# A change to a kernel

A Trainium2 kernel in raw Bass. Each change is traced through the code before it is run; then its result is given, and at the end why.

## The inputs

From the reference program:

~~~python
D_MODEL = 1024
BATCH = 1
SEQ = 1024
DEPTH = 2
CHUNK = 64
N_EVEN = (DEPTH + 1) // 2
N_ODD = DEPTH // 2
RMS_EPS = 1e-6
L2_EPS = 1e-6
F32 = jnp.float32
BRANCH_WIDTH = D_MODEL // 2
MIX_WIDTH = 2 * BRANCH_WIDTH
GDN_HEAD_DIM = 128
GDN_HEADS = BRANCH_WIDTH // GDN_HEAD_DIM
GDN_CONV = 4
SWA_HEAD_DIM = 64
SWA_Q_HEADS = BRANCH_WIDTH // SWA_HEAD_DIM
SWA_KV_HEADS = SWA_Q_HEADS // 4
SWA_KV_WIDTH = SWA_KV_HEADS * SWA_HEAD_DIM
SWA_WINDOW = 128
SWA_WINDOW_CHUNKS = SWA_WINDOW // CHUNK
REL_BUCKETS = 32
REL_MAX_DIST = SWA_WINDOW
S5_GROUP = 16
S5_GROUPS = BRANCH_WIDTH // S5_GROUP
S5_STATE = 64
RWKV_HEAD_DIM = 64
RWKV_HEADS = BRANCH_WIDTH // RWKV_HEAD_DIM
RWKV_DECAY_LORA = 64
RWKV_A_LORA = 64
RWKV_GN_EPS = 64e-5
RWKV_SHIFT_WIDTH = 3 * BRANCH_WIDTH + RWKV_DECAY_LORA + RWKV_A_LORA
EVEN_SIZES = (3 * BRANCH_WIDTH, GDN_HEADS, GDN_HEADS, BRANCH_WIDTH, BRANCH_WIDTH, SWA_KV_WIDTH, SWA_KV_WIDTH, BRANCH_WIDTH)
EVEN_COLS = sum(EVEN_SIZES)
~~~

The reference program's inputs, by name, type and shape:

~~~text
x: float32 [1, 1024, 1024]
even_norm: float32 [1, 1024]
even_w_in: float32 [1, 1024, 3336]
gdn_conv_w: float32 [1, 4, 1536]
gdn_a_log: float32 [1, 4]
gdn_dt_bias: float32 [1, 4]
gdn_out_norm: float32 [1, 128]
swa_q_norm: float32 [1, 64]
swa_k_norm: float32 [1, 64]
swa_sinks: float32 [1, 8]
even_w_out: float32 [1, 1024, 1024]
rel_bias: float32 [32, 8]
odd_norm: float32 [1, 1024]
odd_w_in: float32 [1, 1024, 3200]
s5_lambda_re: float32 [1, 32, 64]
s5_lambda_im: float32 [1, 32, 64]
s5_log_step: float32 [1, 32]
s5_b_re: float32 [1, 32, 64, 16]
s5_b_im: float32 [1, 32, 64, 16]
s5_c_re: float32 [1, 32, 16, 64]
s5_c_im: float32 [1, 32, 16, 64]
s5_d: float32 [1, 512]
s5_w_glu: float32 [1, 512, 1024]
rwkv_mu: float32 [1, 1664]
rwkv_w0: float32 [1, 512]
rwkv_w2: float32 [1, 64, 512]
rwkv_a0: float32 [1, 512]
rwkv_a2: float32 [1, 64, 512]
rwkv_k_k: float32 [1, 512]
rwkv_k_a: float32 [1, 512]
rwkv_r_k: float32 [1, 8, 64]
rwkv_ln_w: float32 [1, 512]
rwkv_ln_b: float32 [1, 512]
odd_w_out: float32 [1, 1024, 1024]
~~~

## The kernel

This version passes the check below. Parts that the changes do not touch are left out, as marked.

~~~python
from contextlib import ExitStack
import math
import numpy as np
import concourse.bass as bass
from concourse import mybir
F32 = mybir.dt.float32
F32R = mybir.dt.float32r
I32 = mybir.dt.int32
ALU = mybir.AluOpType
ACT = mybir.ActivationFunctionType
AX = mybir.AxisListType.X
D, T, P = 1024, 1024, 128
KT = D // P
NT = T // P
W = D // 2
WB = W // P
HG = 4
# ... lines 18 to 54 left out
    for at, n, scale, eps in ((0, 8, 1, 64 * RMS_EPS), (8, 2, 1 / 64, RMS_EPS), (10, 4, 128, 128 * L2_EPS), (14, 4, 1, L2_EPS)):
# ... lines 56 to 62 left out
class Core:
    def __init__(self, nc, ctx):
        self.nc, self.ctx = nc, ctx
        self.taken = []
        self.output_stored = [nc.alloc_semaphore(name=f"output_stored{i}") for i in range(3)]
        ctx.enter_context(nc.allow_non_contiguous_dma(reason="per-channel vectors"))
        self.base = -(-nc.sbuf_base // 64) * 64
# ... lines 70 to 72 left out
    def sem(self, name, kept=False):
        handle = self.nc.alloc_semaphore(name=name)
        if not kept:
            self.taken.append(handle)
        return handle
# ... lines 78 to 95 left out
    def at(self, col, shape, rows=(0, P)):
# ... lines 97 to 106 left out
A_MISC = 3200
A_BIG = 4224
A_F = [20608 + 4096 * i for i in range(7)]
A_T = 49280
# ... lines 111 to 115 left out
        self.eng, self.sem, self.n = eng, sem, 0
# ... lines 117 to 127 left out
def norm_transpose(co, tag, src, gain, ahead, first=None, kept=None, stored=()):
# ... lines 129 to 141 left out
    gained, summed, squared, rooted, inverted, scaled, turned, gained_x, high, low_even, low_odd, one_hot = (
# ... lines 143 to 245 left out
def project_ahead(co, tag, w, blocks, small=None):
    co.weights_in = [co.sem(f"{tag}_w{i}") for i in range(3)]
    co.small_in = co.sem(f"{tag}_small_in")
# ... lines 249 to 271 left out
def side_by_side(co, *programs):
    of = lambda name: [program[name] for program in programs if name in program]
    with co.nc.Block() as block:
        @block.sync
        def _(sp):
            in_turn(sp, *of("sync"))
        @block.tensor
        def _(pe):
            in_turn(pe, *of("tensor"))
        @block.gpsimd
        def _(pool):
            in_turn(pool, *of("gpsimd"))
        @block.scalar
        def _(act):
            in_turn(act, *of("scalar"))
        @block.vector
        def _(dve):
            in_turn(dve, *of("vector"))
    for program in programs:
        co.release(program.get("old", ()))
# ... lines 292 to 298 left out
def project(co, tag, w, blocks, conv_w=None, small=None, mu=None, also=None, beside=None, glu=None):
# ... lines 300 to 339 left out
    co.u_spilled, co.finished, co.small_out = spilled, finished, small_out
    co.convolved = convolved
    tmp_of = lambda n: tmp[0 if n in glu_no else post_no.get(n, 0) % 2]
    with nc.Block() as block:
# ... lines 344 to 503 left out
        def _(dve):
# ... lines 505 to 514 left out
            for n, (col, kind, dst) in enumerate(blocks):
# ... lines 516 to 524 left out
                if kind == "conv":
# ... lines 526 to 528 left out
                    nc.vector.scalar_tensor_tensor(dst, x[:, 1:1 + T], cw[:, c, 0:1], dst, ALU.mult, ALU.add).then_inc(convolved, 1)
# ... lines 530 to 545 left out
def norm_blocks(co, tag, items, params, fetch=(), ahead=(), late=None):
    nc = co.nc
    old = co.old_sems() if late is not None else []
    R, Q = 32, T // 4
    sq = [co.at(A_T + 1024 * i, (T,)) for i in range(3)]
    rows = co.at(A_T + 2048, (Q,))
    high, low = co.row_parts
    scale, eps = (co.at(A_CST + C_PARAM + 2 * params + i, (1,)) for i in range(2))
    first_row = np.cumsum([0] + [P // item[1] for item in items]).tolist()
# ... lines 555 to 557 left out
    N = len(items)
    paired, squared, summed, rooted, inverted, high_r, low_r, spread, normed, gated, fetched = (co.sem(f"{tag}_{x}") for x in (
# ... lines 560 to 563 left out
    with nc.Block() as block:
        if fetch or ahead:
            @block.sync
            def _(sp):
                for dst, src, sem in ahead:
                    sp.dma_start(dst, src).then_inc(sem, 16)
                if late is not None:
                    sp.dma_start(*late).then_inc(late_in, 16)
                for dst, src in fetch:
                    sp.dma_start(dst, src).then_inc(fetched, 16)
                if fetch:
                    sp.wait_ge(fetched, 16 * len(fetch))
        @block.scalar
        def _(act):
            for n, item in enumerate(items):
# ... lines 579 to 582 left out
                nc.scalar.activation(sq[n % 3], item[0], ACT.Square).then_inc(squared, 1)
            act.wait_ge(summed, N)
            nc.scalar.activation(rows, co.ps[:, 0, 0:Q], ACT.Sqrt, bias=eps, scale=scale).then_inc(rooted, 1)
            act.wait_ge(inverted, 1)
            for q, (_, of) in enumerate(quarters):
                nc.scalar.activation(high[:, of], rows, ACT.Copy, scale=own_quarter[:, q:q + 1]).then_inc(high_r, 1)
        @block.gpsimd
        def _(pool):
            for n in gates:
                pool.wait_ge(squared, n + 1)
                nc.gpsimd.tensor_tensor(items[n][0], items[n][0], items[n][3], ALU.mult).then_inc(gated, 1)
            co.clear(pool, old)
        @block.tensor
        def _(pe):
            for n, item in enumerate(items):
                pe.wait_ge(squared, n + 1)
# ... lines 599 to 603 left out
            pe.wait_ge(low_r, 4)
            for n, item in enumerate(items):
                if n >= 3:
                    pe.wait_ge(normed, n - 2)
# ... lines 608 to 615 left out
        def _(dve):
            nc.vector.tensor_copy(pairs.rearrange("p i (m c) -> p (i m) c", c=64), bc(co.at(A_CST + C_ROW, (10,)), 64)).then_inc(paired, 1)
            dve.wait_ge(rooted, 1)
            nc.vector.reciprocal(rows, rows).then_inc(inverted, 1)
            dve.wait_ge(inverted, 1)
            for q, (_, of) in enumerate(quarters):
                dve.wait_ge(high_r, q + 1)
                nc.vector.scalar_tensor_tensor(low[:, of], rows, own_quarter[:, q:q + 1], high[:, of].bitcast(F32), ALU.mult, ALU.subtract).then_inc(low_r, 1)
            for n, (x, group, gain, gate) in enumerate(items):
                dve.wait_ge(spread, n + 1)
                if gate is not None:
                    dve.wait_ge(gated, gates.index(n) + 1)
                v = x.rearrange("p (h t) -> p h t", h=2)
                nc.vector.scalar_tensor_tensor(v, v, gain, co.ps[:, 2 + 2 * (n % 3):4 + 2 * (n % 3), :], ALU.mult, ALU.mult).then_inc(normed, 1)
# ... lines 630 to 632 left out
def diagonal_blocks(nc, dst, store, first, b):
    rows = slice(32 * b, 32 * b + 32)
    return nc.scalar.activation(dst[rows, first:first + 4, :], store[rows, first:first + 4, 32 * b:32 * b + 32], ACT.Copy)
def invert(co, tag, store, at, first_bank=0, four=False, pace=lambda t: t, paces={}, ready=None, free=None):
# ... lines 637 to 648 left out
    cleared, chain, x_ready, v_ready, zeroed, x_placed, v_placed, y_made, y_out, z_made, x10_out, z_out, yy_made, yy_out, zz_made, zz_out = (
        co.sem(f"{tag}_{x}") for x in ("cleared", "chain", "x_ready", "v_ready", "zeroed", "x_placed", "v_placed", "y_made", "y_out", "z_made",
                                       "x10_out", "z_out", "yy_made", "yy_out", "zz_made", "zz_out"))
    pace_of = lambda name: paces.get(name, pace)
    def gpsimd(pool):
        step = pace_of("gpsimd")
        yield step(0)
        if free is not None:
            pool.wait_ge(*free)
        nc.gpsimd.memset(v, 0.0).then_inc(cleared, 1)
        pool.wait_ge(cleared, 1)
        nc.gpsimd.memset(strided(v, 0, (B + 1, B)), 1.0).then_inc(cleared, 1)
        yield step(35)
        pool.wait_ge(v_ready, 1)
        nc.gpsimd.memset(x11[0:32, :, 32:64], 0.0).then_inc(zeroed, 1)
    def vector(dve):
# ... lines 665 to 668 left out
        if ready is not None:
            dve.wait_ge(*ready)
        link(nc.vector.transpose(strided(ub, 0, (1, B), (B, B)), strided(dc, 0, (1, B), (B, M))))
        dve.wait_ge(cleared, 2)
# ... lines 673 to 799 left out
    return dict(gpsimd=gpsimd, vector=vector, scalar=scalar, tensor=tensor, finished=finished)
# ... lines 801 to 815 left out
def gdn_front(co, a_log, dt_bias):
    nc = co.nc
    k = co.at(A_F[1], (HG, T))
    N, Q, ROW = NT * HG, T // 4, 14
# ... lines 820 to 828 left out
    rows = co.at(A_F[3] + 3072, (Q,))
# ... lines 830 to 839 left out
    loaded, on_act, on_dve, on_pe, squared, summed, rooted, inverted, high_r, low_r, spread, normed, cumulated, products, decayed, n_made, clipped, sliced, dch = (
        co.sem(f"gdf_{x}") for x in ("loaded", "on_act", "on_dve", "on_pe", "squared", "summed", "rooted", "inverted", "high_r", "low_r", "spread", "normed",
                                     "cumulated", "products", "decayed", "n_made", "clipped", "sliced", "dch"))
    co.n_sliced, co.n_made = sliced, n_made
# ... lines 844 to 847 left out
    def scalar(act):
        def square(n):
# ... lines 850 to 852 left out
            nc.scalar.activation(sq[n % 3], k[:, n, :], ACT.Square).then_inc(squared, 1)
# ... lines 854 to 876 left out
        nc.scalar.activation(rows, co.ps[:, 4, 0:Q], ACT.Sqrt, bias=eps, scale=scale).then_inc(rooted, 1)
        yield 7
        act.wait_ge(inverted, 1)
        for q, (_, of) in enumerate(quarters):
            nc.scalar.activation(high[:, of], rows, ACT.Copy, scale=own_quarter[:, q:q + 1]).then_inc(high_r, 1)
# ... lines 882 to 900 left out
    def tensor(pe):
        for n in range(HG):
            yield n + 2
            pe.wait_ge(squared, n + 1)
# ... lines 905 to 909 left out
        nc.tensor.matmul(co.ps[:, 5, 0:N], upper, g, start=True, stop=True).then_inc(on_pe, 1)
        nc.tensor.matmul(co.ps[:, 6, 0:N], co.at(A_CST + C_ONE, (P,)), g, start=True, stop=True).then_inc(on_pe, 1)
        for n in range(HG):
            yield 8 + n // 2
            if n == 0:
                pe.wait_ge(low_r, 4)
                pe.wait_ge(on_dve, 4)
            if n >= 2:
                pe.wait_ge(normed, n - 1)
# ... lines 919 to 924 left out
        for c in range(NT):
            yield 10 + 0.5 * c
            ct = slice(c * P, (c + 1) * P)
            if c == 0:
                pe.wait_ge(normed, HG)
# ... lines 930 to 940 left out
    def vector(dve):
# ... lines 942 to 953 left out
        nc.vector.reciprocal(rows, rows).then_inc(inverted, 1)
# ... lines 955 to 962 left out
        nc.vector.tensor_tensor(t1, egl, gc, ALU.subtract).then_inc(on_dve, 1)
        for q, (_, of) in enumerate(quarters):
            dve.wait_ge(high_r, q + 1)
            nc.vector.scalar_tensor_tensor(low[:, of], rows, own_quarter[:, q:q + 1], high[:, of].bitcast(F32), ALU.mult, ALU.subtract).then_inc(low_r, 1)
        for n in range(HG):
# ... lines 968 to 970 left out
            nc.vector.tensor_tensor(v, v, co.ps[:, 4 + 2 * (n % 2):6 + 2 * (n % 2), :], ALU.mult).then_inc(normed, 1)
# ... lines 972 to 980 left out
    return dict(sync=sync, scalar=scalar, tensor=tensor, vector=vector)
# ... lines 982 to 1000 left out
    def gpsimd(pool):
        yield -9
        nc.gpsimd.memset(S, 0.0).then_inc(zeroed, 1)
        for c in range(NT):
            ct = slice(c * P, (c + 1) * P)
            yield 10 * c - 6
            pool.wait_ge(decayed, c + 1)
            nc.gpsimd.tensor_tensor(decay[c % 2], decay[c % 2], incl, ALU.mult).then_inc(masked, 1)
            yield 10 * c - 3
            pool.wait_ge(grown, c + 1)
            pool.wait_ge(products, c + 1)
            nc.gpsimd.tensor_tensor(q[:, :, ct], q[:, :, ct], grow[c % 2], ALU.mult).then_inc(q_scaled, 1)
# ... lines 1013 to 1126 left out
    return dict(gpsimd=gpsimd, tensor=tensor, vector=vector, scalar=scalar)
# ... lines 1128 to 1132 left out
    co.skew = nc.dram_tensor("bias_by_query", (heads, 64 * 192), F32, kind="Internal").ap()
# ... lines 1134 to 1158 left out
    return dict(sync=sync, tensor=tensor, vector=vector)
# ... lines 1160 to 1165 left out
def swa_attend(co, sinks, zb, ahead):
    nc = co.nc
    kd, vw, bias, bias0 = swa_views(co)
    kb, vbp = co.at(A_BIG + 1088, (T,)), co.at(A_BIG, (T + 64,))
# ... lines 1170 to 1174 left out
    pt = [co.at(A_BIG + 13440 + 1024 * i, (C * WB, P)) for i in range(2)]
# ... lines 1176 to 1179 left out
    scored, added, maxed, inverted, powered, normed, turned, pt_out, mixed, gated, dch = (
        co.sem(f"swa_{x}") for x in ("scored", "added", "maxed", "inverted", "powered", "normed", "turned", "pt_out", "mixed", "gated", "dch"))
# ... lines 1182 to 1194 left out
        for to, src, sem in ahead:
            sp.dma_start(to, src).then_inc(sem, 16)
    def gpsimd(pool):
        yield -10
        nc.gpsimd.memset(vbp[:, 0:64], 0.0).then_inc(padded, 1)
        nc.gpsimd.memset(kd[:, :, 0:64], 0.0).then_inc(padded, 1)
        for n in range(steps):
            yield 10 * n + 2
            pool.wait_ge(inverted, n + 1)
            nc.gpsimd.tensor_tensor(sc[n % 3], sc[n % 3], bc(sm[n % 3], P), ALU.mult).then_inc(normed, 1)
    def tensor(pe):
# ... lines 1206 to 1210 left out
        for n in range(-1, steps + 1):
            if n >= 1:
                yield 10 * n + 1
                if n >= 3:
                    pe.wait_ge(gated, n - 2)
# ... lines 1216 to 1223 left out
                last.then_inc(mixed, 1)
            if n + 1 < steps:
# ... lines 1226 to 1235 left out
                for c in range(C):
                    for b in range(WB):
                        m = C * (n + 1) + c
                        for h in range(2):
                            own = slice(64 * h, 64 * h + 64)
# ... lines 1241 to 1243 left out
            if 0 <= n < steps:
                yield 10 * n + 6
                pe.wait_ge(normed, n + 1)
# ... lines 1247 to 1251 left out
    def vector(dve):
# ... lines 1253 to 1263 left out
        for n in range(-1, steps + 1):
            if n >= 1:
                yield 10 * n + 1
                dve.wait_ge(mixed, n)
                z = zb[:, :, C * 64 * (n - 1):C * 64 * n].rearrange("p b (c t) -> p b c t", c=C)
                nc.vector.tensor_tensor(z, z, co.ps[:, 6 + (n - 1) % 2, :].rearrange("p (c b t) -> p b c t", b=WB, c=C), ALU.mult).then_inc(gated, 1)
# ... lines 1270 to 1292 left out
    def scalar(act):
# ... lines 1294 to 1299 left out
        for n in range(-1, steps):
# ... lines 1301 to 1306 left out
                    nc.scalar.activation(sc[i][:, m, :], sc[i][:, m, :], ACT.Exp, bias=nm[i][:, m:m + 1], accum_out=sm[i][:, m:m + 1]).then_inc(powered, 1)
            if n >= 0:
                yield 10 * n + 7
                if n >= 2:
                    act.wait_ge(mixed, n - 1)
                for c in range(C):
# ... lines 1313 to 1320 stand in the diff
    here = A_F[4]
    sq = [co.at(here + 1024 * i, (T,)) for i in range(N)]
    high, low = (co.rounded(f"eo_rows_{n}", here + 2048 + 1024 * i, (T,)) for i, n in enumerate(("hi", "lo")))
    rows = co.at(here, (Q,))
    scale, eps = (co.at(A_CST + C_PARAM + 2 + i, (1,)) for i in range(2))
    own_quarter = co.at(A_CST + C_QUARTER, (4,))
# ... lines 1327 to 1333 stand in the diff
            nc.scalar.activation(sq[n], x[n], ACT.Square).then_inc(squared, 1)
        yield 8
        act.wait_ge(summed, N)
        nc.scalar.activation(rows, co.ps[:, 6, 0:Q], ACT.Sqrt, bias=eps, scale=scale).then_inc(rooted, 1)
        yield 11
# ... lines 1339 to 1349 stand in the diff
            pe.wait_ge(squared, n + 1)
# ... lines 1351 to 1359 stand in the diff
                hs = slice(512 * h, 512 * h + 512)
                spreader = co.hot_r[:, n:n + 1].to_broadcast([P, P])
# ... lines 1362 to 1367 stand in the diff
        yield 11
        dve.wait_ge(inverted, 1)
# ... lines 1370 to 1375 stand in the diff
            for h in range(2):
# ... lines 1377 to 1394 stand in the diff
    to = keep or [rr[t % 3] for t in range(NT)]
    junk = co.at(A_F[5] + 3072, (D,))
    ss, sd, rs = (co.at(A_MISC + 8 + 8 * i, (NT,)) for i in range(3))
# ... lines 1398 to 1409 stand in the diff
        for k in range(3, KT):
            sp.wait_ge(low_w, k - 2)
            sp.dma_start(wr[k % 3], w[w_rows[k], :]).then_inc(loaded[k % 3], 16)
        for t in range(NT):
            sp.wait_ge(added, t + 1)
            sp.dma_start(dst[t * P:(t + 1) * P, :], to[t]).then_inc(stored[t % 3], 16)
            if t + 3 < NT:
                if not keep:
                    sp.wait_ge(stored[t % 3], 16 * (t // 3 + 1))
                sp.dma_start(rr[t % 3], res[(t + 3) * P:(t + 4) * P, :]).then_inc(resin[t % 3], 16)
        if not keep:
            for i in range(3):
                sp.wait_ge(stored[i], 16 * len(range(i, NT, 3)))
# ... lines 1423 to 1432 stand in the diff
        if keep:
            yield base + 40
            for t in range(NT - 1):
                act.wait_ge(added, t + 1)
                if t:
                    act.wait_ge(summed, t)
# ... lines 1439 to 1449 stand in the diff
            for h in range(2):
                hs = slice(h * 512, (h + 1) * 512)
                last = three_passes(nc, co.ps[:, 2 * (t % 4) + h, :], (mh[k][:, ts_], ml[k][:, ts_]), (wh[:, k, hs], wl[:, k, hs]), k == 0, k == KT - 1)
            if k == KT - 1:
                last.then_inc(multiplied, 1)
# ... lines 1455 to 1466 stand in the diff
            pe.wait_ge(added, t - 3)
            for k in range(KT):
                products(t, k)
# ... lines 1470 to 1475 stand in the diff
        for t in range(NT):
            dve.wait_ge(multiplied, t + 1)
            dve.wait_ge(resin[t % 3], 16 * (t // 3 + 1))
            nc.vector.tensor_tensor(to[t], rr[t % 3], co.ps[:, 2 * (t % 4):2 * (t % 4) + 2, :].rearrange("p b n -> p (b n)"), ALU.add).then_inc(added, 1)
            if keep and t < NT - 1:
                dve.wait_ge(summed, t + 1)
# ... lines 1482 to 1488 stand in the diff
    co.xt = [co.rounded(f"xt_{n}", A_BIG + 8192 * i, (KT, T)) for i, n in enumerate(("hi", "lo"))]
    co.w_parts = [[co.rounded(f"w_{n}{i}", A_F[5] + 3072 + 2048 * m + 1024 * i, (KT, P)) for i in range(2)] for m, n in enumerate(("hi", "lo"))]
    co.small_parts = [co.rounded(f"wsmall_{n}", A_MISC + 704 + 64 * i, (KT, 8)) for i, n in enumerate(("hi", "lo"))]
    co.row_parts = [co.rounded(f"rows_{n}", A_T + 1024 * i, (T,)) for i, n in enumerate(("hi", "lo"))]
    co.row_parts_big = [co.rounded(f"rows_big_{n}", A_BIG + 1024 * i, (T,)) for i, n in enumerate(("hi", "lo"))]
    co.two_pairs_r = co.rounded("two_pairs", A_T + 3632, (2, P))
    co.hot_r = co.rounded("one_hot", A_MISC + 832, (32,))
    co.pairs_r = co.rounded("pairs", A_T + 3072, (5, P))
    co.eps_at = {RMS_EPS: A_MISC + 568, GN_EPS: A_MISC + 569, 128 * L2_EPS: A_MISC + 570, 64 * RMS_EPS: A_MISC + 571}
# ... lines 1498 to 1502 left out
def even_layer(co, a, cst, x, dst):
    nc = co.nc
    q, k, v, qb = ([co.at(A_F[i] + T * b, (T,)) for b in range(WB)] for i in range(4))
    za, zb = ([co.at(A_F[i] + T * b, (T,)) for b in range(WB)] for i in (5, 6))
    kb, vb = co.at(A_BIG + 1088, (T,)), co.at(A_BIG + 64, (T,))
# ... lines 1508 to 1510 left out
    zg = nc.dram_tensor("even_gates", (2 * WB, P, T), F32, kind="Internal").ap()
    blocks += [(EVEN["za"] + P * b, "gate", zg[b]) for b in range(WB)]
    blocks += [(EVEN["zb"] + P * b, "gate", zg[WB + b]) for b in range(WB)]
    kvb = nc.dram_tensor("even_keys", (2, P, T), F32, kind="Internal").ap()
# ... lines 1515 to 1517 left out
    qn, kn, on = (co.at(A_MISC + 560 + i, (1,)) for i in range(3))
    col = lambda ap: ap.rearrange("(p o) -> p o", o=1)
    gains_in = co.sem("gains_in")
    gains = [(qn[0:64], col(a["swa_q_norm"][0]), gains_in), (qn[64:128], col(a["swa_q_norm"][0]), gains_in),
             (kn[0:64], col(a["swa_k_norm"][0]), gains_in), (kn[64:128], col(a["swa_k_norm"][0]), gains_in),
             (on, col(a["gdn_out_norm"][0]), gains_in)]
    norm_transpose(co, "en", x, a["even_norm"][0], project_ahead(co, "ep", a["even_w_in"][0], blocks, small) + gains, first=cst)
    project(co, "ep", a["even_w_in"][0], blocks, conv_w=a["gdn_conv_w"][0], small=small, also=(gains_in, 16 * len(gains)),
            beside=together(bias_beside(co, a["rel_bias"], s5_early(co, a)), gdn_front(co, a["gdn_a_log"][0], a["gdn_dt_bias"][0]), gdn_invert(co)))
    norm_blocks(co, "eq", [(x_, 64, qn, None) for x_ in qb] + [(kb, 64, kn, None)] + [(x_, 128, 1.0, None) for x_ in q], 0, late=(kb, kvb[0]),
                fetch=[(vb, kvb[1])] + [(zb[b], zg[WB + b]) for b in range(WB)] + [(za[b], zg[b]) for b in range(WB)])
    w_in = [co.sem(f"eout_w{k}", kept=True) for k in range(3)]
    w_ahead = [(co.at(A_F[3] + 1024 * k, (D,)), a["even_w_out"][0][W + k * P:W + (k + 1) * P, :], sem) for k, sem in enumerate(w_in)]
# ... lines 1531 to 1539 stand in the diff
TWO_PI = 2 * math.pi
TP1 = 6.28125
TP2 = float(np.float32(np.floor((TWO_PI - TP1) * 2 ** 21) / 2 ** 21))
TP3 = TWO_PI - TP1 - TP2
MAGIC = 12582912.0
def complex_product(nc, link, out, x, y, t):
    tt = nc.vector.tensor_tensor
    tt(t[0], x[0], y[0], ALU.mult)
    link(tt(t[1], x[1], y[1], ALU.mult))
    link(tt(out[0], t[0], t[1], ALU.subtract))
# ... lines 1550 to 1563 left out
        self.before = [[whole[:, 0:2, :], whole[:, 2:4, :]], half]
# ... lines 1565 to 1581 left out
def s5_early(co, a):
    s = co.s5 = S5(co)
    co.s5_loaded, co.b_in, co.d_in = (co.sem(f"s5_{x}", kept=True) for x in ("loaded", "b_in", "d_in"))
# ... lines 1585 to 1598 left out
    co.c_in = co.sem("s5_c_in")
    return [(co.s5.cnat[i][:, :, d, :], a[f"s5_c_{name}"][0].rearrange("g c p -> (g c) p").rearrange("(n q) p -> q n p", q=P), co.c_in)
            for i, name in enumerate(("re", "im")) for d in range(2)]
def s5_beside(co, a, u5, y5, ahead):
# ... lines 1603 to 1608 left out
    co.r7_loads = 16 * len(ahead)
# ... lines 1610 to 1614 left out
    co.r7_loaded = ahead_in
    wide = lambda x, n: x.rearrange("p a (o c) -> p a o c", o=1).to_broadcast([P, NPAIR, n, SCH])
    deep = lambda x, n: x.rearrange("p a (k o) -> p a k o", o=1).to_broadcast([P, NPAIR, n, SCH])
    def sync(sp):
# ... lines 1619 to 1640 left out
        for dst, src in ahead:
            sp.dma_start(dst, src).then_inc(ahead_in, 16)
        yield 29
        sp.wait_ge(ahead_in, 16 * len(ahead))
    def gpsimd(pool):
        yield 4
        pool.wait_ge(ck_made, 1)
        for t in s.toep:
            nc.gpsimd.memset(t, 0.0).then_inc(zeroed, 1)
# ... lines 1650 to 1717 left out
    def tensor(pe):
# ... lines 1719 to 1731 left out
        def kernels(b):
# ... lines 1733 to 1739 left out
            for m in range(4):
                for g in range(2):
                    at, rows = 4 * b + m, slice(64 * g, 64 * g + 64)
# ... lines 1743 to 1755 left out
        def outputs(b):
# ... lines 1757 to 1765 left out
            for g in range(2):
                rows = slice(64 * g, 64 * g + 64)
# ... lines 1768 to 1799 left out
    def vector(dve):
# ... lines 1801 to 1862 left out
        for at, powers in ((4, (1, 2, 4)), (5, (8, 16)), (6, (32,)), (7, (64,))):
# ... lines 1864 to 1876 left out
        def scan(b):
# ... lines 1878 to 1886 left out
            for m in range(4):
                keep = mag8[:, 4 * b + m:4 * b + m + 1].to_broadcast([P, P])
# ... lines 1889 to 1916 left out
        def low_of(b):
            dve.wait_ge(high, b + 1)
            tt(s.y_low[b], s.y[b], s.y_high[b].bitcast(F32), ALU.subtract).then_inc(low, 1)
# ... lines 1920 to 1942 left out
    return dict(sync=sync, gpsimd=gpsimd, scalar=scalar, tensor=tensor, vector=vector), dict(x=(s.y_high, s.y_low), low=low)
# ... lines 1944 to 1972 left out
def clearing(co, at=-2, done=None):
    old = co.old_sems() if done is None else co.done_sems(*done)
    def gpsimd(pool):
        yield at
        co.clear(pool, old)
    return dict(gpsimd=gpsimd, old=old)
def beside_preparation(d):
    return dict(
# ... lines 1981 to 1983 left out
        vector=dict(start=0, scan=(d, d + 6), centre=(d + 2, d + 8), keys=(d + 4, d + 10), root=d + 12, low=d + 13.5, decay=(d + 15, d + 18.5), normal=(d + 16.5, d + 17.5),
                    second=(d + 22, d + 25), late=(d + 23.5, d + 26.5), kept=lambda c: d + 30.5 + c))
BESIDE_GLU = dict(
# ... lines 1987 to 1989 left out
    vector=dict(start=24, scan=(24.75, 25.5), centre=(25, 25.5), keys=(25, 25.5), root=25.75, low=26, decay=(26, 27), normal=(26.75, 26.75),
                second=(27, 27.5), late=(27, 27.5), kept=lambda c: 29))
def r7_prepare(co, x, paces):
# ... lines 1993 to 1995 left out
    (started, halved, made, v_placed, tanhed, rated, mixed, kk_raw, squared, summed, rooted, inverted, high_r, low_r, spread, normed, paired, centred, shifted,
     e0_out, e2_out, e1_out, formed, bonus, bout, b_rated, used, zeroed, pairs_made, kept, sliced, dch) = (co.sem(f"r7p{half}_{y}") for y in (
# ... lines 1998 to 2006 left out
    rows = co.at(A_T + 3336, (Q,))
# ... lines 2008 to 2013 left out
    def tensor(pe):
        at = paces["tensor"]
# ... lines 2016 to 2033 left out
        for j in range(2):
            pe.wait_ge(squared, j + 1)
# ... lines 2036 to 2049 left out
        pe.wait_ge(low_r, 4)
# ... lines 2051 to 2058 left out
        for c in range(NT):
# ... lines 2060 to 2063 left out
            if half and 1 <= c <= 2:
                pe.wait_ge(normed, c)
            if not half and c == 0:
                pe.wait_ge(normed, 2)
            if c >= (3 if half else 2):
                pe.wait_ge(kept, c - 2 if half else c - 1)
# ... lines 2070 to 2073 left out
    def scalar(act):
        at = paces["scalar"]
# ... lines 2076 to 2082 left out
        for j in range(2):
# ... lines 2084 to 2090 left out
            nc.scalar.activation(x.b[:, j, :], x.b[:, j, :], ACT.Copy, bias=0.5, scale=0.5).then_inc(mixed, 1)
            act.wait_ge(mixed, 2 * j + 1)
            nc.scalar.activation(x.late[j], x.b[:, j, :], ACT.Identity, bias=c_("omka", j), scale=c_("k_a", j)).then_inc(mixed, 1)
            nc.scalar.activation(x.kk[:, j, :], x.k[:, j, :], ACT.Copy, scale=c_("k_k", j)).then_inc(kk_raw, 1)
            nc.scalar.activation(sq[j], x.k[:, j, :], ACT.Square, scale=c_("k_k", j)).then_inc(squared, 1)
        yield at["root"]
        act.wait_ge(summed, 2)
        nc.scalar.activation(rows, banks(sums_at)[:, 0, 0:Q], ACT.Sqrt, bias=eps, scale=scale).then_inc(rooted, 1)
        for j in range(2):
            if j:
                yield at["high"]
                act.wait_ge(inverted, 1)
                for q, (_, of) in enumerate(quarters):
                    nc.scalar.activation(high[:, of], rows, ACT.Copy, scale=own_quarter[:, q:q + 1]).then_inc(high_r, 1)
# ... lines 2105 to 2112 left out
        for c0, c1 in ((0, 3), (3, 6), (6, 8)):
            yield at["slices"](c1)
            act.wait_ge(kept, c1)
# ... lines 2116 to 2118 left out
    def gpsimd(pool):
        at = paces["gpsimd"]
        for j in range(2):
            yield at["shift"][j]
            pool.wait_ge(centred, j + 1)
            pool.wait_ge(bonus, j + 1)
            nc.gpsimd.tensor_tensor(x.late[j], x.centred[j], x.lw[j], ALU.subtract).then_inc(shifted, 1)
        for j in range(2):
            yield at["rate"][j]
            pool.wait_ge(normed, j + 1)
            nc.gpsimd.tensor_tensor(x.b[:, j, :], x.b[:, j, :], x.kk[:, j, :], ALU.mult).then_inc(b_rated, 1)
        yield at["zero"]
        if half == 0:
            pool.wait_ge(spread, 2)
            pool.wait_ge(centred, 2)
            nc.gpsimd.memset(x.n_st, 0.0).then_inc(zeroed, 1)
        else:
            pool.wait_ge(used, 4)
            nc.gpsimd.memset(x.n_st, 0.0).then_inc(zeroed, 1)
            pool.wait_ge(used, 8)
            for ring in x.ring:
                nc.gpsimd.memset(ring, 0.0).then_inc(zeroed, 1)
    def vector(dve):
        link = Chain(dve, dch)
        tt, ts = nc.vector.tensor_tensor, nc.vector.tensor_scalar
        at = paces["vector"]
# ... lines 2145 to 2154 left out
        for j in range(2):
# ... lines 2156 to 2163 left out
            tt(v3(x.centred[j]), g, g[:, :, P // 2 - 1:P // 2].to_broadcast([P, NT, P]), ALU.subtract).then_inc(centred, 1)
            yield at["keys"][j]
            dve.wait_ge(kk_raw, j + 1)
            dve.wait_ge(squared, j + 1)
            dve.wait_ge(mixed, 2 * j + 2)
# ... lines 2169 to 2180 left out
        def normal(j):
            dve.wait_ge(spread, j + 1)
            v = x.kk[:, j, :].rearrange("p (h t) -> p h t", h=2)
            tt(v, v, banks(spread_at[j]), ALU.mult).then_inc(normed, 1)
        yield at["root"]
        dve.wait_ge(rooted, 1)
        nc.vector.reciprocal(rows, rows).then_inc(inverted, 1)
# ... lines 2188 to 2190 left out
        for q, (_, of) in enumerate(quarters):
            dve.wait_ge(high_r, q + 1)
            nc.vector.scalar_tensor_tensor(low[:, of], rows, own_quarter[:, q:q + 1], high[:, of].bitcast(F32), ALU.mult, ALU.subtract).then_inc(low_r, 1)
# ... lines 2194 to 2209 left out
        for c in range(NT):
# ... lines 2211 to 2214 left out
            nc.vector.copy_predicated(x.n_st[:, 4 * c:4 * c + 4, :].rearrange("p (j a) t -> p a j t", a=2),
                                      strict.rearrange("p (a j t) -> p a j t", a=1, j=1).to_broadcast([P, 2, 2, P]),
                                      banks(c)[:, :, 0:2 * P].rearrange("p a (j t) -> p a j t", j=2)).then_inc(kept, 1)
    return dict(tensor=tensor, scalar=scalar, gpsimd=gpsimd, vector=vector)
def r7_state(co, x):
# ... lines 2220 to 2225 left out
    zeroed, turned, tok_out, pairs_made, kept, rs, r_out, solved, sa_out, ys, y_out, grown, added, updated = (
        co.sem(f"r7s{half}_{y}") for y in ("zeroed", "turned", "tok_out", "pairs_made", "kept", "rs", "r_out", "solved", "sa_out", "ys", "y_out", "grown", "added", "updated"))
# ... lines 2228 to 2231 left out
    def gpsimd(pool):
        yield -1
        nc.gpsimd.memset(S, 0.0).then_inc(zeroed, 1)
    def tensor(pe):
# ... lines 2236 to 2246 left out
        def pairs(c, j):
            ct = slice(c * P, (c + 1) * P)
            if c or j:
                pe.wait_ge(kept, 4 * c + 2 * j)
            for i, (key, query) in enumerate(((x.b, x.r), (x.k, x.kk), (x.k, x.r))):
                for a, rows in enumerate(halves):
                    last = nc.tensor.matmul(scores(2 * j + a)[:, i * P:(i + 1) * P], key[rows, j, ct], query[rows, j, ct], start=True, stop=True)
# ... lines 2254 to 2265 left out
        for c in range(NT):
            ct = slice(c * P, (c + 1) * P)
# ... lines 2268 to 2270 left out
            pe.wait_ge(kept, 4 * c + 4)
# ... lines 2272 to 2310 left out
    def vector(dve):
        def keep(c, j):
            if c >= 2:
                dve.wait_ge(ys, c - 1)
            for h in (2 * j, 2 * j + 1):
                dve.wait_ge(pairs_made, 4 * c + h + 1)
                nc.vector.copy_predicated(x.ring[c % 2][:, h, :, :], mask, scores(h).rearrange("p (s t) -> p s t", s=3)).then_inc(kept, 1)
        yield -1
        keep(0, 0)
        keep(0, 1)
        for c in range(NT):
# ... lines 2322 to 2326 left out
            if c + 1 < NT:
                yield 10 * c + 3
                keep(c + 1, 0)
                yield 10 * c + 6
                keep(c + 1, 1)
# ... lines 2332 to 2362 left out
    return dict(gpsimd=gpsimd, tensor=tensor, vector=vector, scalar=scalar)
def gates_of(co, gates):
# ... lines 2365 to 2372 left out
    co.gates_in = gates_in
    return dict(sync=sync)
def r7_finish(co, x, gated, at, first_bank, pace):
    nc = co.nc
    half = x.half
    y = x.kk.rearrange("p j (g v) -> p (j g) v", v=64)
    sq = co.at(at, (32, 64))
    yt = [co.at(at + 2048 + 1024 * j, (T,)) for j in range(2)]
    mean, var, rs = (co.at(A_MISC + 680 + 32 * i, (32,)) for i in range(3))
# ... lines 2382 to 2388 stand in the diff
        link(nc.vector.tensor_reduce(mean, y, AX, ALU.add))
        link(nc.vector.tensor_scalar(mean, mean, 1.0 / 64, None, ALU.mult))
        yield pace(2)
        link(nc.vector.tensor_tensor(y, y, bc(mean, 64), ALU.subtract))
        yield pace(4)
        link(nc.vector.tensor_tensor(sq, y, y, ALU.mult))
# ... lines 2395 to 2399 left out
        nc.vector.tensor_tensor(y, y, bc(rs, 64), ALU.mult).then_inc(normed, 1)
        for j in range(2):
            yield pace(13 + 4 * j)
            dve.wait_ge(mapped, j + 1)
            link(nc.vector.tensor_tensor(yt[j], yt[j], x.bon[:, j, :], ALU.add))
            yield pace(14 + 4 * j)
            if gated is not None:
                dve.wait_ge(*gated)
            nc.vector.tensor_tensor(x.r[:, j, :], x.zd[:, j, :], yt[j], ALU.mult).then_inc(done, 1)
    def scalar(act):
# ... lines 2410 to 2412 left out
        for j in range(2):
            yield pace(12.4 + 4 * j)
            act.wait_ge(turned, j + 1)
            nc.scalar.activation(yt[j], co.ps[:, first_bank:first_bank + 2, :].rearrange("p h t -> p (h t)"), ACT.Identity, bias=c_("ln_b", j), scale=c_("ln_w", j)).then_inc(mapped, 1)
    def tensor(pe):
        for j in range(2):
            yield pace(10 + 5 * j)
            pe.wait_ge(normed, 1)
            if j:
                pe.wait_ge(mapped, 1)
# ... lines 2423 to 2425 left out
    return dict(vector=vector, scalar=scalar, tensor=tensor)
def odd_layer(co, a, x, dst, tiles):
    nc = co.nc
    u5 = nc.dram_tensor("u_by_chunk", (W, SC8, P), F32, kind="Internal").ap()
    y5 = nc.dram_tensor("y_by_chunk", (W, SC8, P), F32, kind="Internal").ap()
    zg = nc.dram_tensor("odd_gates", (2 * WB, P, T), F32, kind="Internal").ap()
    oc = nc.dram_tensor("s5_out", (WB, P, T), F32, kind="Internal").ap()
    r, k, v, zc = ([co.at(A_F[i] + T * b, (T,)) for b in range(WB)] for i in (1, 2, 3, 0))
    at = lambda name, b: ODD[name] + P * b
    blocks = [(at("u", b), "turned", u5[b * P:(b + 1) * P, :, :].rearrange("p j c -> p (j c)")) for b in range(WB)]
    blocks += [(at("zc", b), "turned_gate", zg[b]) for b in range(WB)] + [(at("zd", b), "gate", zg[WB + b]) for b in range(WB)]
    blocks += [(at("r", b), "shift", r[b]) for b in range(WB)] + [(ODD["wa"], "shift", co.at(A_F[4], (T,)))]
    first, second = R7(co, 0), R7(co, 1)
    blocks += [(at("k", b), "shift", k[b]) for b in range(WB)] + [(at("v", b), "shift", (v[:3] + [second.v3_made])[b]) for b in range(WB)]
    blocks += [(P * b, "glu", oc[b]) for b in range(WB)]
    first_load = len(co.taken)
    loads = project_ahead(co, "op", a["odd_w_in"][0], blocks) + s5_ahead(co, a)
    last_load = len(co.taken)
    norm_transpose(co, "on", x, a["odd_norm"][0], loads, **tiles)
    cleared = clearing(co, at=2.5, done=(first_load, last_load))
    s5, gelu = s5_beside(co, a, u5, y5, r7_ahead(co, a))
    project(co, "op", a["odd_w_in"][0], blocks, mu=a["rwkv_mu"][0], beside=together(s5, r7_prepare(co, first, BESIDE_GLU), cleared),
            glu=dict(w=a["s5_w_glu"][0], gate=zg, x=gelu["x"], low=gelu["low"]))
    co.release(cleared["old"])
# ... lines 2450 to 2458 stand in the diff
          "rwkv_a2", "rwkv_k_k", "rwkv_k_a", "rwkv_r_k", "rwkv_ln_w", "rwkv_ln_b", "odd_w_out"]
def build(nc, a, cst, out):
    with ExitStack() as ctx:
        co = Core(nc, ctx)
        h = nc.dram_tensor("h_between_layers", (T, D), F32, kind="Internal").ap()
        start(co)
        tiles = even_layer(co, a, cst, a["x"][0], h)
        odd_layer(co, a, h, out[0], tiles)
def kernel(**inputs):
# ... lines 2468 to 2474 left out
    out = nc.dram_tensor("out", (1, T, D), F32, kind="ExternalOutput").ap()
# ... lines 2476 to 2478 left out
~~~

## The check

Each version is built for the chip and then run in the instruction-level simulator with its race detector on. The run must end, and the outputs must be finite and agree with the reference within bounds. A version can fail by a data race, a semaphore race, a deadlock, NaN or inf, wrong values, a read of memory that it has not written, or a refusal by the build. The simulator fills memory that was never written with NaN and refuses most reads of bytes that still belong to an earlier tile.

## Change 1, to the kernel above

~~~diff
--- before.py
+++ after.py
@@ -1313,8 +1313,8 @@
                     act.wait_ge(turned, C * n + c + 1)
                     nc.scalar.activation(pt[n % 2][:, WB * c:WB * c + WB, :], banks[:, WB * c:WB * c + WB, :], ACT.Copy).then_inc(pt_out, 1)
     return dict(sync=sync, gpsimd=gpsimd, tensor=tensor, vector=vector, scalar=scalar)
-NORM_PACES = dict(scalar=(0, 4, 7, 7.5), gpsimd=(0, 1, 2, 6), tensor=(3, 8, 10, 11), vector=(1, 5, 7, 8))
-FINISH_PACES = dict(scalar=(5, 7.5, 10, 12.5), gpsimd=(5, 7.5, 10, 12.5), tensor=(8, 11.5, 15, 18.5), vector=(6, 9.5, 11, 15.5))
+NORM_PACES = dict(scalar=(0, 0.5, 4, 7), tensor=(3, 8, 10, 11), vector=(1, 2, 5, 7))
+FINISH_PACES = dict(scalar=(0, 1, 6, 8, 9, 13), tensor=(8, 9, 11, 12, 16, 17), vector=(3, 9, 10, 15, 19, 20))
 def delta_norm(co, x, gain, gate):
     nc = co.nc
     Q, N = T // 4, WB
@@ -1327,7 +1327,7 @@
     quarters = [(slice(32 * q, 32 * q + 32), slice(Q * q, Q * q + Q)) for q in range(4)]
     squared, summed, rooted, inverted, high_r, low_r, spread, gated = (
         co.sem(f"eo_{n}") for n in ("squared", "summed", "rooted", "inverted", "high_r", "low_r", "spread", "gated"))
-    co.delta_normed = normed = co.sem("eo_normed")
+    normed = co.sem("eo_normed")
     def scalar(act):
         yield 1
         for n in range(N):
@@ -1339,11 +1339,6 @@
         act.wait_ge(inverted, 1)
         for q, (_, of) in enumerate(quarters):
             nc.scalar.activation(high[:, of], rows, ACT.Copy, scale=own_quarter[:, q:q + 1]).then_inc(high_r, 1)
-    def gpsimd(pool):
-        for n in range(N):
-            yield 5
-            pool.wait_ge(squared, n + 1)
-            nc.gpsimd.tensor_tensor(x[n], x[n], gate[n], ALU.mult).then_inc(gated, 1)
     def tensor(pe):
         yield 4
         for n in range(N):
@@ -1351,9 +1346,9 @@
             for own, of in quarters:
                 last = nc.tensor.matmul(co.ps[own, 6, 0:Q], co.at(A_CST + C_SUM + 31 - n, (32,)), sq[n][:, of], start=n == 0, stop=n == N - 1)
             last.then_inc(summed, 1)
-        yield 12
-        pe.wait_ge(low_r, 4)
         for n in range(N):
+            yield 10.95 + 0.1 * n
+            pe.wait_ge(low_r, 4)
             for h in range(2):
                 if n >= 1:
                     pe.wait_ge(normed, 2 * n - 1 + h)
@@ -1362,6 +1357,10 @@
                 nc.tensor.matmul(co.ps[:, 6 + h, :], spreader, low[:, hs], start=True, stop=False)
                 nc.tensor.matmul(co.ps[:, 6 + h, :], spreader, high[:, hs], start=False, stop=True).then_inc(spread, 1)
     def vector(dve):
+        yield 3
+        for n in range(2):
+            dve.wait_ge(squared, n + 1)
+            nc.vector.tensor_tensor(x[n], x[n], gate[n], ALU.mult).then_inc(gated, 1)
         yield 9
         dve.wait_ge(rooted, 1)
         nc.vector.reciprocal(rows, rows).then_inc(inverted, 1)
@@ -1370,6 +1369,9 @@
         for q, (_, of) in enumerate(quarters):
             dve.wait_ge(high_r, q + 1)
             nc.vector.scalar_tensor_tensor(low[:, of], rows, own_quarter[:, q:q + 1], high[:, of].bitcast(F32), ALU.mult, ALU.subtract).then_inc(low_r, 1)
+        for n in range(2, N):
+            dve.wait_ge(squared, n + 1)
+            nc.vector.tensor_tensor(x[n], x[n], gate[n], ALU.mult).then_inc(gated, 1)
         yield 12
         for n in range(N):
             dve.wait_ge(gated, n + 1)
@@ -1377,18 +1379,17 @@
                 hs = slice(512 * h, 512 * h + 512)
                 dve.wait_ge(spread, 2 * n + h + 1)
                 nc.vector.scalar_tensor_tensor(x[n][:, hs], x[n][:, hs], gain, co.ps[:, 6 + h, :], ALU.mult, ALU.mult).then_inc(normed, 1)
-    return dict(scalar=scalar, gpsimd=gpsimd, tensor=tensor, vector=vector)
-def project_out(co, tag, w, mixed, hi_at, lo_at, res, dst, stored, paces, ready, w_at, first_row=0, fetched=False, fetch=(), keep=None):
+    return dict(scalar=scalar, tensor=tensor, vector=vector), normed
+def project_out(co, tag, w, mixed, hi_at, lo_at, res, dst, stored, paces, ready, freed, w_at, rows, early, fetched=False, fetch={}, keep=None):
     nc = co.nc
     mh, ml = ([co.rounded(f"{tag}_{n}{k}", at[k], (T,)) for k in range(KT)] for n, at in (("mh", hi_at), ("ml", lo_at)))
     wh, wl = co.xt
     wr = [co.at(w_at + 1024 * i, (D,)) for i in range(3)]
     rr = [co.at(A_T + 1024 * i, (D,)) for i in range(3)]
-    early = WB
-    w_rows = [slice((first_row + k * P) % D, (first_row + k * P) % D + P) for k in range(KT)]
+    w_rows = [slice(row, row + P) for row in rows]
     loaded = fetched or [co.sem(f"{tag}_w{i}") for i in range(3)]
     resin = [co.sem(f"{tag}_r{i}") for i in range(3)]
-    mixed_in = [co.sem(f"{tag}_mixed_in{i}") for i in range(len(fetch))]
+    mixed_in = {k: co.sem(f"{tag}_mixed_in{k}") for k in fetch}
     high_w, high_m, low_w, low_m, multiplied, added = (
         co.sem(f"{tag}_{x}") for x in ("high_w", "high_m", "low_w", "low_m", "multiplied", "added"))
     base = 20
@@ -1398,12 +1399,10 @@
     summed, squared, rooted, rated = (co.sem(f"{tag}_{x}") for x in ("summed", "squared", "rooted", "rated"))
     def sync(sp):
         yield 0
-        for k in range(3):
-            if not fetched:
+        if not fetched:
+            for k in range(3):
                 sp.dma_start(wr[k], w[w_rows[k], :]).then_inc(loaded[k], 16)
-            if k < len(fetch):
-                sp.dma_start(*fetch[k]).then_inc(mixed_in[k], 16)
-        for k in range(3, len(fetch)):
+        for k in fetch:
             sp.dma_start(*fetch[k]).then_inc(mixed_in[k], 16)
         for k in range(3):
             sp.dma_start(rr[k], res[k * P:(k + 1) * P, :]).then_inc(resin[k], 16)
@@ -1423,10 +1422,10 @@
     def scalar(act):
         for k in range(KT):
             yield paces["scalar"][k] if k < early else base + k
-            if k < len(fetch):
+            if k in fetch:
                 act.wait_ge(mixed_in[k], 16)
-            if k == early:
-                act.wait_ge(*ready)
+            if k in ready:
+                act.wait_ge(*ready[k])
             nc.scalar.activation(mh[k], mixed[k], ACT.Copy).then_inc(high_m, 1)
             act.wait_ge(loaded[k % 3], 16 * (k // 3 + 1))
             nc.scalar.activation(wh[:, k, :], wr[k % 3], ACT.Copy).then_inc(high_w, 1)
@@ -1439,11 +1438,6 @@
                 nc.scalar.activation(junk, keep[t], ACT.Square, accum_out=ss[:, t:t + 1]).then_inc(summed, 1)
                 act.wait_ge(squared, t + 1)
                 nc.scalar.activation(sd[:, t:t + 1], ss[:, t:t + 1], ACT.Sqrt).then_inc(rooted, 1)
-    def gpsimd(pool):
-        for k in range(KT):
-            yield paces["gpsimd"][k] if k < early else base + k
-            pool.wait_ge(high_m, k + 1)
-            nc.gpsimd.tensor_tensor(ml[k], mixed[k], mh[k].bitcast(F32), ALU.subtract).then_inc(low_m, 1)
     def tensor(pe):
         def products(t, k):
             ts_ = slice(t * P, (t + 1) * P)
@@ -1455,12 +1449,14 @@
         for k in range(KT):
             yield paces["tensor"][k] if k < early else base + 2 + k
             if k == early:
-                pe.wait_ge(*ready)
+                pe.wait_ge(*freed)
                 for k_ in range(early):
                     products(3, k_)
             pe.wait_ge(low_m, k + 1)
             pe.wait_ge(low_w, k + 1)
             for t in range(3 if k < early else 4):
+                if t and k < early:
+                    yield paces["tensor"][k] + 0.1 * t
                 products(t, k)
         yield base + 40
         for t in range(4, NT):
@@ -1470,6 +1466,8 @@
     def vector(dve):
         for k in range(KT):
             yield paces["vector"][k] if k < early else base + k
+            dve.wait_ge(high_m, k + 1)
+            nc.vector.tensor_tensor(ml[k], mixed[k], mh[k].bitcast(F32), ALU.subtract).then_inc(low_m, 1)
             dve.wait_ge(high_w, k + 1)
             nc.vector.tensor_tensor(wl[:, k, :], wr[k % 3], wh[:, k, :].bitcast(F32), ALU.subtract).then_inc(low_w, 1)
         yield base + 40
@@ -1482,7 +1480,7 @@
                 nc.vector.tensor_scalar(ss[:, t:t + 1], ss[:, t:t + 1], 1.0 / D, RMS_EPS, ALU.mult, ALU.add).then_inc(squared, 1)
                 dve.wait_ge(rooted, t + 1)
                 nc.vector.reciprocal(rs[:, t:t + 1], sd[:, t:t + 1]).then_inc(rated, 1)
-    return dict(sync=sync, scalar=scalar, gpsimd=gpsimd, tensor=tensor, vector=vector)
+    return dict(sync=sync, scalar=scalar, tensor=tensor, vector=vector)
 def start(co):
     nc = co.nc
     co.constants_in, co.identity_in, set_ = co.sem("constants"), co.sem("identity"), co.sem("epsilons")
@@ -1531,9 +1529,11 @@
     side_by_side(co, swa_attend(co, a["swa_sinks"][0], co.at(A_F[6], (WB, T)), w_ahead), gdn_state(co))
     kept = [co.at(A_F[4 if t < 4 else 3] + 1024 * (t % 4), (D,)) for t in range(NT)]
     out_stored = [co.sem(f"eout_stored{i}", kept=True) for i in range(3)]
-    side_by_side(co, clearing(co, at=100), delta_norm(co, v, on, za),
+    normed, delta_normed = delta_norm(co, v, on, za)
+    side_by_side(co, clearing(co, at=100), normed,
                  project_out(co, "eout", a["even_w_out"][0], zb + v, [A_F[0] + 1024 * k for k in range(KT)], [A_F[6] + 1024 * k for k in range(WB)] + [A_F[2] + 1024 * k for k in range(WB)],
-                             x, dst, out_stored, NORM_PACES, (co.delta_normed, 2 * WB), A_F[3], first_row=W, fetched=w_in, keep=kept))
+                             x, dst, out_stored, NORM_PACES, {WB + b: (delta_normed, 2 * b + 2) for b in range(WB)}, (delta_normed, 2 * WB), A_F[3],
+                             rows=[(W + k * P) % D for k in range(KT)], early=WB, fetched=w_in, keep=kept))
     return dict(kept=kept, stored=[(out_stored[i], 16 * len(range(i, NT, 3))) for i in range(3)])
 SG, SP, SCH, SC8 = 32, 64, 16, 8
 NPAIR = SG // 2
@@ -2382,7 +2382,7 @@
     ident = co.at(A_CST + C_ID, (P,))
     summed, rooted, normed, turned, mapped, done, dch = (co.sem(f"r7n{half}_{y_}") for y_ in ("summed", "rooted", "normed", "turned", "mapped", "done", "dch"))
     c_ = lambda n, j: x.cols[n][:, x.b0 + j:x.b0 + j + 1]
-    co.finish_done = done
+    co.finish_done, co.finish_mapped = done, mapped
     def vector(dve):
         link = Chain(dve, dch)
         yield pace(0)
@@ -2450,9 +2450,11 @@
     side_by_side(co, clearing(co, at=4), invert(co, "ri0", first.n_st, R7_INVERT[0]), r7_prepare(co, second, beside_preparation(33)))
     side_by_side(co, clearing(co, at=4), r7_state(co, first), invert(co, "ri1", second.n_st, R7_INVERT[1], pace=lambda t: 1.5 * t))
     side_by_side(co, clearing(co, at=4), gates_of(co, zg), r7_state(co, second), r7_finish(co, first, (co.gates_in, 64), A_BIG, 0, lambda t: 5 + 3.4 * t))
-    side_by_side(co, clearing(co, at=100), r7_finish(co, second, None, A_BIG + 4096, 6, lambda t: t),
-                 project_out(co, "oout", a["odd_w_out"][0], zc + r, [A_F[2] + 1024 * k for k in range(KT)], [A_F[0] + 1024 * k for k in range(KT)], x, dst,
-                             co.output_stored, FINISH_PACES, (co.finish_done, 2), A_F[4], fetch=[(zc[b], oc[b]) for b in range(WB)]))
+    finish = r7_finish(co, second, None, A_BIG + 4096, 6, lambda t: t)
+    side_by_side(co, clearing(co, at=100), finish,
+                 project_out(co, "oout", a["odd_w_out"][0], r[:2] + zc + r[2:], [A_F[2] + 1024 * k for k in range(KT)], [A_F[1] + 1024 * k for k in (0, 1)] + [A_F[0] + 1024 * k for k in range(4)] + [A_F[1] + 1024 * k for k in (2, 3)], x, dst,
+                             co.output_stored, FINISH_PACES, {6 + j: (co.finish_done, j + 1) for j in range(2)}, (co.finish_mapped, 2), A_F[4],
+                             rows=[W, W + P, 0, P, 2 * P, 3 * P, W + 2 * P, W + 3 * P], early=6, fetch={2 + b: (zc[b], oc[b]) for b in range(WB)}))
 INPUTS = ["x", "even_norm", "even_w_in", "gdn_conv_w", "gdn_a_log", "gdn_dt_bias", "gdn_out_norm", "swa_q_norm", "swa_k_norm",
           "swa_sinks", "even_w_out", "rel_bias", "odd_norm", "odd_w_in", "s5_lambda_re", "s5_lambda_im", "s5_log_step",
           "s5_b_re", "s5_b_im", "s5_c_re", "s5_c_im", "s5_d", "s5_w_glu", "rwkv_mu", "rwkv_w0", "rwkv_w2", "rwkv_a0",
~~~

### Trace

1. Hunks in order.
 - NORM_PACES and FINISH_PACES lose `gpsimd`; FINISH gets six entries.
 - `delta_norm`: `co.delta_normed` becomes a local; the gating multiplies (x[n], gate[n], sem `gated`) move from gpsimd to vector; PE spread steps move to 10.95 + 0.1n (banks 6, 7). It returns a pair.
 - `project_out`: `ready` becomes a dict, `freed` is new, `rows`, `early` and dict `fetch` are new; the `ml` subtraction moves from gpsimd to vector; PE yields between t.
 - `even_layer`: `delta_norm` is called on its own line before `side_by_side(co, clearing(co, at=100), normed, ...`.
 - `r7_finish` also exports `co.finish_mapped`.
 - `odd_layer`: `finish = r7_finish(...)` comes before `clearing`; mixed order is r[:2] + zc + r[2:], early=6.

2. Even layer, DVE order by step: k=0 at 1, k=1 at 2, gates 0 and 1 at 3, k=2 at 5, k=3 at 7, reciprocal at 9, lows and gates 2, 3 at 11, normed at 12. ACT: 0, 0.5, squares at 1, 4, 7, sqrt at 8, highs at 11. PE: k=0 at 3, sums at 4, k=1 at 8, k=2 at 10, spread n=0 at 10.95, k=3 at 11, spread n=1 at 11.05.
 Can these block each other? ACT k=3 waits `loaded[0]` at 32, which needs low_w 1 from DVE step 1. PE at 10.95 waits low_r 4, from DVE 11, from ACT 11, from `inverted` at DVE 9, from ACT 8, from `summed` at PE 4. No cycle. Spread n=1 waits normed 1 and 2, which need only spread 1 and 2 and gated 1.

3. Does the moved gate race with the square? `dve.wait_ge(squared, n + 1)` precedes each multiply, and the final scaling waits `gated` n+1, so the same-engine read-after-write, which the Trainium skill's VectorE page says needs a semaphore, has one.

4. Bank 6: sqrt reads it, and low_r 4 follows rooted, so the n=0 spread is ordered after that read. `freed` = normed 8 covers the last DVE read of banks 6 and 7 before `products(3, k_)`. mh[4+b] waits normed 2b+2, that is both halves of v[b]. Ordered.

5. Odd layer rows: r[0], r[1] get W and W+P; zc[0..3] get 0 to 384; r[2], r[3] get W+256 and W+384. `fetch` keys 2..5 load zc. The ml tiles lie in place on their mixed tiles. The pairing is right.

6. Odd progress. PE k=3 at 12 waits low_w 4 from DVE 15; DVE 13 waits mapped 1 from ACT 12.4 from the PE transpose at 10, earlier than 12. PE k=4 at 16 waits DVE 19; DVE 17 waits mapped 2, from ACT 16.4, from PE 15. ACT k=5 at 13 waits low_w 3 from DVE 10. Nothing printed closes a cycle; the reduction and sqrt lines of `r7_finish` are left out.

7. Overlap with early=6: wh[:, k] lies at A_BIG + 1024k. `sq` of the finish is A_BIG+4096 to 6144, that is wh[4] and wh[5]; yt is wh[6] and wh[7]. Can ACT overwrite sq at k=4? That write follows `loaded[1]` at 32, behind low_w 2 on DVE at 9; the printed square stands at 4, its reduction is hidden. wh[6] waits done 1 and wh[7] waits done 2, after the yt reads. Where bon and zd of the second half lie is left out, so mh[4], mh[5] and wl[4], wl[5] cannot be judged.

8. PSUM in the odd layer: early products use banks 0 to 5, the finish 6 and 7. `freed` = mapped 2 is after ACT's last read of 6 and 7. Closed.

9. Removed gpsimd programs: which semaphores does Pool still touch? Only `clearing`: `old = co.old_sems()` is evaluated when `clearing(...)` is called, and the generator does `yield at`, then `co.clear(pool, old)`. `sem` does `self.taken.append(handle)` for every name that is not `kept`. Before the change `clearing(co, at=100)` was the first argument of `side_by_side`, so its list was formed before `delta_norm` and `project_out` took theirs.

10. Now `normed, delta_normed = delta_norm(co, v, on, za)` runs first. Its eight `co.sem` handles (eo_squared, eo_summed, ..., eo_gated) and eo_normed are in `taken` before `clearing` asks for old ones. Is `old_sems` able to tell them from finished ones? Its body is left out. The printed uses treat it as a snapshot of `taken`: `norm_blocks` calls it ahead of its own `co.sem` calls, every other `side_by_side` passes `clearing` first, and the variant for loads passes indices from `len(co.taken)`. Nothing printed marks a handle as in use, other than `kept=True`, which the eo_ handles lack.

11. So the old list holds nine semaphores of the block that is running. When does the clear run? `at=100` only orders programs on one engine's queue. Pool formerly carried gates and subtractions with waits ahead of the clear; both were removed, so the clear is Pool's only work and no printed wait stands before it. It starts with the block, while ACT increments eo_squared and PE and DVE wait on it. Engines order themselves only through semaphores, as the Trainium skill's architecture page says. A clear between `squared` reaching 2 and `dve.wait_ge(squared, n + 1)` would also lose counts; unordered on any timing.

12. The odd layer repeats it: `finish = r7_finish(...)` takes r7n1_summed, rooted, normed, turned, mapped, done and dch before `clearing`, and there too the clear is Pool's only work. ACT's `ready[6]` and PE's `freed` wait on two of them.

13. Weighing: dataflow, banks and step orders hold as far as printed. The fault is the call order, met first in the even layer's output block: a Pool clear covering eo_ semaphores with no order against their increments and waits. It holds on every schedule if `old_sems` is a snapshot of `taken`, as its callers imply. A hang from lost counts could follow, but the unordered clear should be reported first. Forecast: a semaphore race.

Verdict before the run: it fails with a semaphore race (chance of passing: 17 in 100).

### Result

The version failed with a semaphore race.

~~~text
SemaphoreRace: Pool (I-5281) clears semaphore 251:eo_squared from 4 to 0 but is not ordered after these increments of it, which may then land after it:
  Activation (I-5298) (incremented it to 1)
  Activation (I-5299) (incremented it to 2)
  Activation (I-5300) (incremented it to 3)
  Activation (I-5301) (incremented it to 4)
~~~

## Trying a fix

Steps 9 to 12 found this: Pool's clear I-5281 covers `eo_squared`, while Activation's increments I-5298 to I-5301 are `delta_norm`'s four squares. A repair can snapshot the old semaphores before `delta_norm` takes its own, and in the odd layer before `r7_finish` does.

~~~diff
--- before.py
+++ after.py
@@ -1530,6 +1530,7 @@
     kept = [co.at(A_F[4 if t < 4 else 3] + 1024 * (t % 4), (D,)) for t in range(NT)]
     out_stored = [co.sem(f"eout_stored{i}", kept=True) for i in range(3)]
+    clear_old = clearing(co, at=100)
     normed, delta_normed = delta_norm(co, v, on, za)
-    side_by_side(co, clearing(co, at=100), normed,
+    side_by_side(co, clear_old, normed,
                  project_out(co, "eout", a["even_w_out"][0], zb + v, [A_F[0] + 1024 * k for k in range(KT)], [A_F[6] + 1024 * k for k in range(WB)] + [A_F[2] + 1024 * k for k in range(WB)],
                              x, dst, out_stored, NORM_PACES, {WB + b: (delta_normed, 2 * b + 2) for b in range(WB)}, (delta_normed, 2 * WB), A_F[3],
@@ -2451,6 +2452,7 @@
     side_by_side(co, clearing(co, at=4), r7_state(co, first), invert(co, "ri1", second.n_st, R7_INVERT[1], pace=lambda t: 1.5 * t))
     side_by_side(co, clearing(co, at=4), gates_of(co, zg), r7_state(co, second), r7_finish(co, first, (co.gates_in, 64), A_BIG, 0, lambda t: 5 + 3.4 * t))
+    clear_old = clearing(co, at=100)
     finish = r7_finish(co, second, None, A_BIG + 4096, 6, lambda t: t)
-    side_by_side(co, clearing(co, at=100), finish,
+    side_by_side(co, clear_old, finish,
                  project_out(co, "oout", a["odd_w_out"][0], r[:2] + zc + r[2:], [A_F[2] + 1024 * k for k in range(KT)], [A_F[1] + 1024 * k for k in (0, 1)] + [A_F[0] + 1024 * k for k in range(4)] + [A_F[1] + 1024 * k for k in (2, 3)], x, dst,
                              co.output_stored, FINISH_PACES, {6 + j: (co.finish_done, j + 1) for j in range(2)}, (co.finish_mapped, 2), A_F[4],
~~~

Both lists are again formed before the running block's handles are taken, as in the passing version, so no live semaphore is cleared. The number of semaphores does not grow. The remaining risk is a fault hidden behind the first: with `early=6` the tiles `mh[4]` and `mh[5]` are written while the finish runs, `wl[4]` and `wl[5]` behind its last DVE step, and the places of `bon` and `zd` are left out. A pass is the likelier outcome. Chance of passing: 84 in 100.

The patched version passed the check.

The run confirms that forming both lists before the new handles are taken satisfies the race detector; the patched version was not run on a chip. The patch cures the fault: the clear no longer covers semaphores of the running block, and no wait is added. It gives up no part of the change. The message named only the even layer, and the odd layer's hunk was not tested alone, so it is not proven necessary.

## Why change 1 failed

The case turns on when the list is formed: a clear that nothing orders may cover only semaphores that the running block does not use. Before the change `clearing(co, at=100)` was the first argument of `side_by_side`, so its list preceded the block's own handles. On a chip, engines synchronize only through semaphores, as the Trainium skill states, so a clear that lands after one of the increments of `eo_squared`, while a wait for a higher count is still to pass, would drop counts and leave that wait of DVE or PE unmet: likely a hang, not run. A clear that lands before the first increment would drop nothing, but no semaphore guarantees that timing.

The trace in hindsight. The forecast was right. Steps 9 to 11 decided it: the changed call order, handles entering `taken`, and a Pool queue left with no wait before the clear.

Step 10 rested on the left-out body of `old_sems`; the message settles that the list includes `eo_squared`. Step 12's second instance in the odd layer is not named by the message; the patched version mends it as well.

Step 10 is false in "every other `side_by_side` passes `clearing` first": the one with `swa_attend(...)` and `gdn_state(co)` passes no `clearing`.

Step 7's doubt about the hidden reduction and the places of `bon` and `zd` is settled only for the simulator, since the patched version leaves those lines alone and passes.

To carry over. When a call that takes semaphores is moved, check whether a snapshot of semaphores to clear is now formed after it, and whether anything orders the clear after the increments and waits of the semaphores that it covers.
